# A change to a kernel

A Trainium2 kernel in Tile. Each change is traced through the code before it is run; then its result is given, and at the end why.

## The inputs

From the reference program:

~~~python
D_MODEL = 1024
BATCH = 1
SEQ = 2048
DEPTH = 1
DEC_BATCH = 1
DEC_SEQ = 32
PAST_LEN = 256
CHUNK = 64
N_PREV_CHUNKS = 8
BAND_CHUNKS = N_PREV_CHUNKS + 1
MIX_WIDTH = D_MODEL
A_WIDTH = MIX_WIDTH // 2
A_HEAD_DIM = 64
A_HEADS = A_WIDTH // A_HEAD_DIM
MAX_REL = 128
N_REL = 2 * MAX_REL + 1
B_WIDTH = MIX_WIDTH - A_WIDTH
B_HEAD_DIM = 64
B_HEADS = B_WIDTH // (2 * B_HEAD_DIM)
B_V_DIM = 2 * B_HEAD_DIM
ROPE_THETA = 500000.0
ROPE_DIM = B_HEAD_DIM // 4
EPS = 1e-6
Q_BLOCK = 128
IN_COLS = 4 * A_WIDTH + 4 * B_WIDTH
IN_SPLITS = tuple(int(v) for v in np.cumsum([A_WIDTH] * 4 + [B_WIDTH] * 4)[:-1])
kernel_name = "hybrid_chunkband_diffattn_stream_step"
_drawn_inputs = setup_inputs
def setup_inputs(seed: int = 0) -> dict:
    key = jax.random.key(seed)
    ks = jax.random.split(key, 17)
    a_keep = min(N_PREV_CHUNKS * CHUNK, PAST_LEN)
    nrm = lambda k, shape, sc: jax.random.normal(k, shape, jnp.float32) * sc
    return {
        'x_prompt': nrm(ks[0], (BATCH, SEQ, D_MODEL), 1.0),
        'x_sample': nrm(ks[1], (DEC_BATCH, DEC_SEQ, D_MODEL), 1.0),
        'cache_a_k': nrm(ks[2], (DEPTH, DEC_BATCH, a_keep, A_HEADS, A_HEAD_DIM), 1.0),
        'cache_a_v': nrm(ks[3], (DEPTH, DEC_BATCH, a_keep, A_HEADS, A_HEAD_DIM), 1.0),
        'cache_b_k': nrm(ks[4], (DEPTH, DEC_BATCH, PAST_LEN, B_HEADS, 2, B_HEAD_DIM), 1.0),
        'cache_b_v': nrm(ks[5], (DEPTH, DEC_BATCH, PAST_LEN, B_HEADS, B_V_DIM), 1.0),
        'norm_gain': 1.0 + nrm(ks[6], (DEPTH, D_MODEL), 0.05),
        'w_in': nrm(ks[7], (DEPTH, D_MODEL, IN_COLS), D_MODEL ** -0.5),
        'w_out': nrm(ks[8], (DEPTH, MIX_WIDTH, D_MODEL), MIX_WIDTH ** -0.5),
        'rel_bias': nrm(ks[9], (DEPTH, A_HEADS, N_REL), 0.1),
        'lambda_q1': nrm(ks[10], (DEPTH, B_HEAD_DIM), 0.1),
        'lambda_k1': nrm(ks[11], (DEPTH, B_HEAD_DIM), 0.1),
        'lambda_q2': nrm(ks[12], (DEPTH, B_HEAD_DIM), 0.1),
        'lambda_k2': nrm(ks[13], (DEPTH, B_HEAD_DIM), 0.1),
        'subln_gain': 1.0 + nrm(ks[14], (DEPTH, B_V_DIM), 0.05),
        'final_gain': 1.0 + nrm(ks[15], (D_MODEL,), 0.05),
    }
def setup_inputs(seed=0):
    import zlib
    import numpy as np
    out = dict(_drawn_inputs(seed))
    spreads = {}
    factors = {'rel_bias': 21.615, 'lambda_q1': 8.0, 'subln_gain': 3.574, 'lambda_q2': 3.622}
    for name, (base, spread) in spreads.items():
        noise = np.random.default_rng([zlib.crc32(name.encode()), seed]).standard_normal(out[name].shape)
        drawn = base * np.exp(spread * noise) if base else spread * noise
        out[name] = __import__('jax').numpy.asarray(drawn.astype(out[name].dtype))
    for name, factor in factors.items():
        out[name] = (out[name] * factor).astype(out[name].dtype)
    return out
~~~

## The kernel

This version passes the check below.

~~~python
from contextlib import ExitStack
import concourse.bass as bass
import concourse.tile as tile
from concourse import mybir
from concourse.masks import make_identity
from concourse._compat import with_exitstack
F32 = mybir.dt.float32
F32R = mybir.dt.float32r
AF = mybir.ActivationFunctionType
ALU = mybir.AluOpType
AX = mybir.AxisListType
P = 128
D = 1024
SEQ = 2048
NS = 32
PAST = 256
KT = D // P
NT = SEQ // P
NCH = NT // 2
EPS = 1e-6
LAMBDA_INIT = 0.2
NEG = -1.0e30
BAND = 640
SK = PAST + NS
@with_exitstack
def hybrid_step(
    ctx: ExitStack,
    tc: tile.TileContext,
    x_p: bass.AP,
    x_s: bass.AP,
    cak: bass.AP,
    cav: bass.AP,
    cbk: bass.AP,
    cbv: bass.AP,
    norm_gain: bass.AP,
    w_in: bass.AP,
    w_out: bass.AP,
    bias_p: bass.AP,
    bias_s: bass.AP,
    lams: bass.AP,
    subln: bass.AP,
    final_gain: bass.AP,
    rope_c: bass.AP,
    rope_s: bass.AP,
    y_p: bass.AP,
    y_s: bass.AP,
    akp: bass.AP,
    avp: bass.AP,
    bkp: bass.AP,
    bvp: bass.AP,
    aks: bass.AP,
    avs: bass.AP,
    bks: bass.AP,
    bvs: bass.AP,
):
    nc = tc.nc
    PE, DVE, ACT, POOL, SP = nc.tensor, nc.vector, nc.scalar, nc.gpsimd, nc.sync
    x_pv = x_p.rearrange("b s d -> (b s) d")
    x_sv = x_s.rearrange("b s d -> (b s) d")
    y_pv = y_p.rearrange("b s d -> (b s) d")
    y_sv = y_s.rearrange("b s d -> (b s) d")
    cakv = cak.rearrange("l b s h e -> (l b s) (h e)")
    cavv = cav.rearrange("l b s h e -> (l b s) (h e)")
    cbkv = cbk.rearrange("l b s h m e -> (l b s) (h m e)")
    cbvv = cbv.rearrange("l b s h e -> (l b s) (h e)")
    akpv = akp.rearrange("l b s h e -> (l b s) (h e)")
    avpv = avp.rearrange("l b s h e -> (l b s) (h e)")
    bkpv = bkp.rearrange("l b s h m e -> (l b s) (h m e)")
    bvpv = bvp.rearrange("l b s h e -> (l b s) (h e)")
    aksv = aks.rearrange("l b s h e -> (l b s) (h e)")
    avsv = avs.rearrange("l b s h e -> (l b s) (h e)")
    bksv = bks.rearrange("l b s h m e -> (l b s) (h m e)")
    bvsv = bvs.rearrange("l b s h e -> (l b s) (h e)")
    const = ctx.enter_context(tc.tile_pool(name="const", bufs=1))
    pool = ctx.enter_context(tc.tile_pool(name="work", bufs=2))
    psum = ctx.enter_context(tc.tile_pool(name="ps", bufs=1, space=bass.MemoryType.PSUM))
    dram = ctx.enter_context(tc.tile_pool(name="scratch", bufs=1, space=bass.MemoryType.DRAM))
    def e_tile(name):
        return pool.tile([P, 512], F32, name=name, tag="e", bufs=13)
    def big_tile(name):
        return pool.tile([P, 1024], F32, name=name, tag="big", bufs=3)
    def st_tile(name, n, bufs=4):
        return pool.tile([P, n], F32, name=name, tag=name, bufs=bufs)
    def s_psum():
        return psum.tile([P, 2, 512], F32, name="s_ps", tag="s", bufs=2)
    def t_psum():
        return psum.tile([P, 512], F32, name="t_ps", tag="t", bufs=2)
    def o_psum():
        return psum.tile([P, 512], F32, name="o_ps", tag="o", bufs=1)
    def z_psum():
        return psum.tile([P, 512], F32, name="z_ps", tag="z", bufs=1)
    ACT.preload_act_table_set("natural_log_exp_and_others")
    ident = const.tile([P, P], F32, name="ident")
    make_identity(nc, ident)
    onesd = const.tile([P, P], F32, name="onesd")
    DVE.memset(onesd, 1.0 / P)
    eps_t = const.tile([P, 1], F32, name="eps_t")
    DVE.memset(eps_t, EPS)
    one_t = const.tile([P, 1], F32, name="one_t")
    DVE.memset(one_t, 1.0)
    ropec = const.tile([P, NT + 1, 16], F32, name="ropec")
    ropes = const.tile([P, NT + 1, 16], F32, name="ropes")
    gcol = const.tile([P, 1], F32, name="gcol")
    nlam = const.tile([P, 1], F32, name="nlam")
    bsm = const.tile([NS, 2, SK], F32, name="bsm")
    hTs = const.tile([P, KT, 2 * NS], F32R, name="hTs")
    oTs = const.tile([P, KT, 2 * NS], F32R, name="oTs")
    qh = [const.tile([P, 2, 256], F32R, name=f"qh{i}") for i in range(2)]
    ql = [const.tile([P, 2, 256], F32R, name=f"ql{i}") for i in range(2)]
    for t in ql:
        POOL.memset(t[64:128, 0, :].bitcast(F32), 0.0)
        POOL.memset(t[0:64, 1, :].bitcast(F32), 0.0)
    p3h = [const.tile([P, 5, P], F32R, name=f"p3h{i}") for i in range(2)]
    p3l = [const.tile([P, 5, P], F32R, name=f"p3l{i}") for i in range(2)]
    for t in p3h + p3l:
        POOL.memset(t[:, 0, :].bitcast(F32), 0.0)
        POOL.memset(t[:, 4, :].bitcast(F32), 0.0)
    qzs = const.tile([P, 2, NS], F32, name="qzs")
    POOL.memset(qzs, 0.0)
    hT_d = [dram.tile([P, 2, KT, P], F32R, name=f"hTd{t}", tag=f"hTd{t}") for t in range(NT)]
    oT_d = [dram.tile([P, 2, KT, P], F32R, name=f"oTd{t}", tag=f"oTd{t}") for t in range(NT)]
    def small_loads():
        SP.dma_start(out=ropec, in_=rope_c)
        SP.dma_start(out=ropes, in_=rope_s)
        SP.dma_start(out=gcol, in_=subln)
        DVE.tensor_scalar(gcol, gcol, 1.0 - LAMBDA_INIT, 0.0, ALU.mult, ALU.add)
        lt = e_tile("lt")
        lv = lt[:, 0:256].rearrange("p (a e) -> p a e", a=4)
        SP.dma_start(out=lt[:, 0:256], in_=lams.broadcast_to([P, 256]))
        lp = lt[:, 256:384].rearrange("p (a e) -> p a e", a=2)
        DVE.tensor_tensor(lp, lv[:, 0:4:2, :], lv[:, 1:4:2, :], ALU.mult)
        ls = st_tile("ls", 2, 1)
        DVE.tensor_reduce(ls, lp, AX.X, ALU.add)
        le = st_tile("le", 2, 1)
        ACT.activation(le, ls, AF.Exp)
        DVE.scalar_tensor_tensor(nlam, le[:, 1:2], LAMBDA_INIT, le[:, 0:1], ALU.subtract, ALU.subtract)
        SP.dma_start(out=aksv[0:PAST - NS, :], in_=cakv[NS:PAST, :])
        SP.dma_start(out=avsv[0:PAST - NS, :], in_=cavv[NS:PAST, :])
    def load_w(wsrc, tags=("whi", "wlo")):
        his, los = [], []
        for k in range(KT):
            raw = pool.tile([P, 512], F32, name="wraw", tag="wraw", bufs=2)
            SP.dma_start(out=raw, in_=wsrc[k])
            hi = pool.tile([P, 512], F32R, name="whi", tag=tags[0], bufs=9)
            lo = pool.tile([P, 512], F32R, name="wlo", tag=tags[1], bufs=9)
            POOL.tensor_scalar(hi, raw, 1.0, 0.0, ALU.mult, ALU.add)
            POOL.tensor_tensor(lo, raw, hi.bitcast(F32), ALU.subtract)
            his.append(hi)
            los.append(lo)
        return his, los
    def rstd_of(ss, n, rows=P, newton=True):
        v = st_tile("rv", 1)
        DVE.tensor_scalar(v[0:rows], ss[0:rows], 1.0 / n, EPS, ALU.mult, ALU.add)
        ln = st_tile("rln", 1)
        ACT.activation(ln[0:rows], v[0:rows], AF.Ln)
        r = st_tile("rr", 1)
        ACT.activation(r[0:rows], ln[0:rows], AF.Exp, scale=-0.5)
        q = st_tile("rq", 1)
        DVE.scalar_tensor_tensor(q[0:rows], r[0:rows], r[0:rows, 0:1], v[0:rows], ALU.mult, ALU.mult)
        DVE.tensor_scalar(q[0:rows], q[0:rows], -0.5, 1.5, ALU.mult, ALU.add)
        r2 = st_tile("rr2", 1)
        DVE.tensor_tensor(r2[0:rows], r[0:rows], q[0:rows], ALU.mult)
        return r2
    def norm_rows(src, rows, gain_t, junk):
        xt = big_tile("xt")
        SP.dma_start(out=xt[0:rows], in_=src)
        ss = st_tile("ss0", 1)
        ACT.activation(junk[0:rows], xt[0:rows], AF.Square, accum_out=ss[0:rows])
        r = rstd_of(ss, D, rows)
        DVE.scalar_tensor_tensor(xt[0:rows], xt[0:rows], r[0:rows, 0:1], gain_t[0:rows], ALU.mult, ALU.mult)
        return xt
    def ht_tile():
        return pool.tile([P, 2, KT, P], F32R, name="hT", tag="hT", bufs=3)
    def make_hT(t, gain_t):
        hT = ht_tile()
        h = norm_rows(x_pv[t * P:(t + 1) * P, :], P, gain_t, hT[:, 1].rearrange("p k t -> p (k t)"))
        for g in range(2):
            tp = t_psum()
            for j in range(4):
                k = 4 * g + j
                PE.transpose(out=tp[:, j * P:(j + 1) * P], in_=h[:, k * P:(k + 1) * P], identity=ident)
            tv = tp.rearrange("p (k t) -> p k t", k=4)
            ACT.copy(out=hT[:, 0, 4 * g:4 * g + 4, :], in_=tv)
            DVE.tensor_tensor(hT[:, 1, 4 * g:4 * g + 4, :], tv, hT[:, 0, 4 * g:4 * g + 4, :].bitcast(F32), ALU.subtract)
        SP.dma_start(out=hT_d[t].bitcast(F32), in_=hT.bitcast(F32))
        return hT
    def make_hTs(gain_t):
        h = norm_rows(x_sv, NS, gain_t, ht_tile()[:, 1].rearrange("p k t -> p (k t)"))
        tp = t_psum()
        for k in range(KT):
            PE.transpose(out=tp[:, k * NS:(k + 1) * NS], in_=h[0:NS, k * P:(k + 1) * P], identity=ident[0:NS, 0:NS])
        tv = tp[:, 0:KT * NS].rearrange("p (k t) -> p k t", k=KT)
        ACT.copy(out=hTs[:, :, 0:NS], in_=tv)
        DVE.tensor_tensor(hTs[:, :, NS:2 * NS], tv, hTs[:, :, 0:NS].bitcast(F32), ALU.subtract)
    def load_T(src):
        hT = ht_tile()
        SP.dma_start(out=hT[:, 0].bitcast(F32), in_=src[:, 0].bitcast(F32))
        SP.dma_start(out=hT[:, 1].bitcast(F32), in_=src[:, 1].bitcast(F32))
        return hT
    def project(hT, W, zp):
        his, los = W
        for k in range(KT):
            PE.matmul(zp, hT[:, 0, k, :], his[k], start=(k == 0), stop=False)
            PE.matmul(zp, hT[:, 0, k, :], los[k], start=False, stop=False)
            PE.matmul(zp, hT[:, 1, k, :], his[k], start=False, stop=(k == KT - 1))
    def project_s(T, W, zp):
        his, los = W
        for k in range(KT):
            PE.matmul(zp[0:2 * NS], T[:, k, :], his[k], start=(k == 0), stop=False)
            PE.matmul(zp[0:2 * NS], T[:, k, :], los[k], start=False, stop=(k == KT - 1))
    def rope(zv, ct, st, rows, n):
        ta = pool.tile([P, 2, 4, 16], F32, name="ropet", tag="ropet", bufs=2)
        tb = pool.tile([P, 2, 4, 16], F32, name="ropeu", tag="ropeu", bufs=2)
        tav, tbv = ta[0:rows, 0:n], tb[0:rows, 0:n]
        sh = [rows, n, 4, 16]
        DVE.tensor_tensor(tav, zv[:, :, :, 0:16], ct.unsqueeze(2).broadcast_to(sh), ALU.mult)
        sh = [rows, n, 4, 8]
        DVE.tensor_tensor(tbv[:, :, :, 0:8], zv[:, :, :, 8:16], st[:, :, 0:8].unsqueeze(2).broadcast_to(sh), ALU.mult)
        DVE.tensor_tensor(tbv[:, :, :, 8:16], zv[:, :, :, 0:8], st[:, :, 8:16].unsqueeze(2).broadcast_to(sh), ALU.mult)
        DVE.tensor_tensor(zv[:, :, :, 0:16], tav, tbv, ALU.add)
    def silu(g, rows, n):
        gt_full = pool.tile([P, 2, P], F32, name="gate", tag="gate", bufs=2)
        ga_full = pool.tile([P, 2, P], F32, name="gabs", tag="gabs", bufs=1)
        gt, ga = gt_full[0:rows, 0:n], ga_full[0:rows, 0:n]
        ACT.activation(ga, g, AF.Abs)
        ACT.activation(ga, ga, AF.Exp, scale=-1.0)
        ACT.activation(ga, ga, AF.Ln, bias=one_t[0:rows])
        DVE.scalar_tensor_tensor(ga, g, 0.0, ga, ALU.min, ALU.subtract)
        ACT.activation(ga, ga, AF.Exp)
        POOL.tensor_tensor(gt, g, ga, ALU.mult)
        return gt_full
    parity = [0]
    def chunk_qkv(u, isB, c, hTs2, W):
        z = pool.tile([P, 2, 512], F32, name="z", tag="z", bufs=2)
        for tt in range(2):
            zp = z_psum()
            project(hTs2[tt], W, zp)
            ACT.copy(out=z[:, tt, :], in_=zp)
        i = u % 4
        if isB:
            zr = z[:, :, 0:256].rearrange("p t (g e) -> p t g e", g=4)
            rope(zr, ropec[:, 2 * c:2 * c + 2, :], ropes[:, 2 * c:2 * c + 2, :], P, 2)
        for tt in range(2):
            t = 2 * c + tt
            if isB:
                SP.dma_start(out=bkpv[t * P:(t + 1) * P, i * P:(i + 1) * P], in_=z[:, tt, 128:256])
                SP.dma_start(out=bvpv[t * P:(t + 1) * P, i * P:(i + 1) * P], in_=z[:, tt, 256:384])
            elif t >= 12:
                r0 = (t - 12) * P
                SP.dma_start(out=akpv[r0:r0 + P, i * P:(i + 1) * P], in_=z[:, tt, 128:256])
                SP.dma_start(out=avpv[r0:r0 + P, i * P:(i + 1) * P], in_=z[:, tt, 256:384])
        tp = t_psum()
        for tt in range(2):
            PE.transpose(out=tp[:, tt * P:(tt + 1) * P], in_=z[:, tt, 128:256], identity=ident)
            PE.transpose(out=tp[:, 256 + tt * P:256 + (tt + 1) * P], in_=z[:, tt, 0:128], identity=ident)
        ks = pool.tile([P, 2, 256], F32R, name="ks", tag="ks", bufs=9)
        tk, tq = tp[:, 0:256], tp[:, 256:512]
        par = parity[0]
        parity[0] ^= 1
        QH, QL = qh[par], ql[par]
        lo_, hi_ = slice(0, 64), slice(64, 128)
        ACT.copy(out=ks[lo_, 0, :], in_=tk[lo_])
        ACT.copy(out=ks[hi_, 1, :], in_=tk[hi_])
        DVE.tensor_tensor(ks[hi_, 0, :], tk[lo_], ks[lo_, 0, :].bitcast(F32), ALU.subtract)
        DVE.tensor_tensor(ks[lo_, 1, :], tk[hi_], ks[hi_, 1, :].bitcast(F32), ALU.subtract)
        ACT.activation(QH[lo_, 0, :], tq[lo_], AF.Copy, scale=0.125)
        ACT.activation(QH[hi_, 0, :], tq[lo_], AF.Copy, scale=0.125)
        ACT.activation(QH[lo_, 1, :], tq[hi_], AF.Copy, scale=0.125)
        ACT.activation(QH[hi_, 1, :], tq[hi_], AF.Copy, scale=0.125)
        DVE.scalar_tensor_tensor(QL[lo_, 0, :], tq[lo_], 0.125, QH[lo_, 0, :].bitcast(F32), ALU.mult, ALU.subtract)
        DVE.scalar_tensor_tensor(QL[hi_, 1, :], tq[hi_], 0.125, QH[hi_, 1, :].bitcast(F32), ALU.mult, ALU.subtract)
        vt = pool.tile([P, 2, 2, P], F32R, name="vt", tag="vt", bufs=9)
        zv = z[:, :, 256:384]
        if isB:
            vh, vl = vt[:, :, 0, :], vt[:, :, 1, :]
            POOL.tensor_scalar(vh, zv, 1.0, 0.0, ALU.mult, ALU.add)
            DVE.tensor_tensor(vl, zv, vh.bitcast(F32), ALU.subtract)
        else:
            for m in range(2):
                src = zv[:, :, 64 * m:64 * m + 64]
                vh = vt[:, :, m, 64 * m:64 * m + 64]
                vl = vt[:, :, m, 64 - 64 * m:128 - 64 * m]
                POOL.tensor_scalar(vh, src, 1.0, 0.0, ALU.mult, ALU.add)
                DVE.tensor_tensor(vl, src, vh.bitcast(F32), ALU.subtract)
        gate = silu(z[:, :, 384:512], P, 2)
        return ks, vt, QH, QL, gate
    def qk(sp_ap, QH, QL, ks, m, tt):
        qs = slice(tt * P, (tt + 1) * P)
        PE.matmul(sp_ap, QH[:, m, qs], ks[:, m, :], start=True, stop=False)
        PE.matmul(sp_ap, QL[:, m, qs], ks[:, m, :], start=False, stop=True)
    p3n = [0]
    def split_p(blocks, kind):
        tp = t_psum()
        for i, b in enumerate(blocks):
            PE.transpose(out=tp[:, i * P:(i + 1) * P], in_=b, identity=ident)
        if kind == "full":
            ph = pool.tile([P, 512], F32R, name="ph", tag="ph", bufs=2)
            pl = pool.tile([P, 512], F32R, name="pl", tag="pl", bufs=2)
            ACT.copy(out=ph, in_=tp)
            DVE.tensor_tensor(pl, tp, ph.bitcast(F32), ALU.subtract)
            return [(t[:, 0:256], t[:, 256:512]) for t in (ph, pl)]
        j = p3n[0]
        p3n[0] ^= 1
        ph, pl = p3h[j], p3l[j]
        tv = tp[:, 0:384].rearrange("p (b t) -> p b t", b=3)
        ACT.copy(out=ph[:, 1:4, :], in_=tv)
        DVE.tensor_tensor(pl[:, 1:4, :], tv, ph[:, 1:4, :].bitcast(F32), ALU.subtract)
        if kind == "diag":
            return [(t[:, 1:3, :], t[:, 0:4:3, :]) for t in (ph, pl)]
        return [(t[:, 1:5:3, :], t[:, 2:4, :]) for t in (ph, pl)]
    def finish_o(u, c, gate, o_src, isB):
        gp = t_psum()
        for tt in range(2):
            PE.transpose(out=gp[:, tt * P:(tt + 1) * P], in_=gate[:, tt, :], identity=ident)
        og = pool.tile([P, 256], F32, name="og", tag="og", bufs=2)
        DVE.tensor_tensor(og, o_src, gp[:, 0:256], ALU.mult)
        oT = pool.tile([P, 2, 256], F32R, name="oT", tag="oT", bufs=2)
        ACT.copy(out=oT[:, 0, :], in_=og)
        POOL.tensor_tensor(oT[:, 1, :], og, oT[:, 0, :].bitcast(F32), ALU.subtract)
        for tt in range(2):
            SP.dma_start(out=oT_d[2 * c + tt][:, :, u, :].bitcast(F32), in_=oT[:, :, tt * P:(tt + 1) * P].bitcast(F32))
    def subnorm(ob, n):
        sq = pool.tile([P, 256], F32, name="sq", tag="sq", bufs=1)
        op, vp = ob[:, 0:n], ob[:, 256:256 + n]
        ACT.activation(sq[:, 0:n], op, AF.Square)
        PE.matmul(vp, onesd, sq[:, 0:n], start=True, stop=True)
        rs = pool.tile([P, 256], F32, name="rs", tag="rs", bufs=1)
        ACT.activation(rs[:, 0:n], vp, AF.Ln, bias=eps_t)
        ACT.activation(rs[:, 0:n], rs[:, 0:n], AF.Exp, scale=-0.5)
        on = pool.tile([P, 256], F32, name="on", tag="on", bufs=1)
        DVE.scalar_tensor_tensor(on[:, 0:n], op, gcol[:, 0:1], rs[:, 0:n], ALU.mult, ALU.mult)
        return on
    def softmax_diff(nb, nmx, sm, rows=P):
        a = st_tile("da", 8, 3)
        av = a.rearrange("p (m b) -> p m b", m=2)[0:rows, :, 0:nb]
        r = st_tile("dr", 2)
        if nb == 1:
            DVE.reciprocal(av, sm)
            DVE.tensor_scalar(av[:, 1], av[:, 1], nlam[0:rows, 0:1], 0.0, ALU.mult, ALU.add)
            return av
        nm = st_tile("dn", 2)
        DVE.tensor_reduce(nm[0:rows], nmx, AX.X, ALU.min)
        f = st_tile("df", 8)
        fv = f.rearrange("p (m b) -> p m b", m=2)[0:rows, :, 0:nb]
        DVE.tensor_tensor(fv, nm[0:rows].unsqueeze(2).broadcast_to([rows, 2, nb]), nmx, ALU.subtract)
        ACT.activation(fv, fv, AF.Exp)
        fs = st_tile("dfs", 8)
        fsv = fs.rearrange("p (m b) -> p m b", m=2)[0:rows, :, 0:nb]
        DVE.tensor_tensor(fsv, fv, sm, ALU.mult)
        DVE.tensor_reduce(r[0:rows], fsv, AX.X, ALU.add)
        DVE.reciprocal(r[0:rows], r[0:rows])
        DVE.tensor_scalar(r[0:rows, 1:2], r[0:rows, 1:2], nlam[0:rows, 0:1], 0.0, ALU.mult, ALU.add)
        DVE.tensor_tensor(av, fv, r[0:rows].unsqueeze(2).broadcast_to([rows, 2, nb]), ALU.mult)
        return av
    def attn_b(u, c, kss, vts, QH, QL, gate):
        attn = []
        vts = list(vts)
        for tt in range(2):
            t = 2 * c + tt
            nk = (t + 1) * P
            nb = (nk + 511) // 512
            nmx = st_tile("nmx", 8, 3).rearrange("p (m b) -> p m b", m=2)
            sm = st_tile("sm", 8, 3).rearrange("p (m b) -> p m b", m=2)
            es = []
            for b in range(nb):
                w = min(512, nk - b * 512)
                sp = s_psum()
                for m in range(2):
                    for j in range((w + 255) // 256):
                        qk(sp[:, m, j * 256:(j + 1) * 256], QH, QL, kss[2 * b + j], m, tt)
                if b == nb - 1:
                    DVE.memset(sp[0:64, :, w - 64:w], NEG)
                DVE.tensor_reduce(nmx[:, :, b], sp[:, :, 0:w], AX.X, ALU.max, negate=True)
                eb = []
                for m in range(2):
                    e = e_tile("e")
                    ACT.activation(e[:, 0:w], sp[:, m, 0:w], AF.Exp, bias=nmx[:, m, b:b + 1], accum_out=sm[:, m, b:b + 1])
                    eb.append(e)
                es.append((eb, w))
            av = softmax_diff(nb, nmx[:, :, 0:nb], sm[:, :, 0:nb])
            row = []
            for b, (eb, w) in enumerate(es):
                POOL.tensor_scalar(eb[0][:, 0:w], eb[0][:, 0:w], av[:, 0, b:b + 1], 0.0, ALU.mult, ALU.add)
                DVE.scalar_tensor_tensor(eb[1][:, 0:w], eb[1][:, 0:w], av[:, 1, b:b + 1], eb[0][:, 0:w], ALU.mult, ALU.add)
                row.append(eb[1])
            attn.append(row)
        yield
        def blk(tt, kt):
            return attn[tt][kt // 4][:, (kt % 4) * P:(kt % 4 + 1) * P]
        op = o_psum()
        for kp in range(c + 1):
            k0, k1 = 2 * kp, 2 * kp + 1
            if kp < c:
                pts = split_p([blk(0, k0), blk(1, k0), blk(0, k1), blk(1, k1)], "full")
            else:
                pts = split_p([blk(0, k0), blk(1, k0), blk(1, k1)], "diag")
            for kk in range(2):
                first, last = (kp == 0 and kk == 0), (kp == c and kk == 1)
                vh, vl = vts[kp][:, kk, 0, :], vts[kp][:, kk, 1, :]
                PE.matmul(op[:, 0:256], vh, pts[0][kk], start=first, stop=False)
                PE.matmul(op[:, 0:256], vl, pts[0][kk], start=False, stop=False)
                PE.matmul(op[:, 0:256], vh, pts[1][kk], start=False, stop=last)
        on = subnorm(op, 256)
        finish_o(u, c, gate, on, True)
    def attn_a(u, c, kss, vts, QH, QL, gate, bias):
        c0 = max(0, c - 2)
        vts = list(vts)
        rows = {}
        for m in range(2):
            for tt in range(2):
                t = 2 * c + tt
                k0 = max(0, t - 4)
                w = (t - k0 + 1) * P
                s0 = (k0 - 2 * c0) * P
                b0 = (k0 - t + 4) * P
                sp = s_psum().rearrange("p a b -> p (a b)")
                for cc in range(c0, c + 1):
                    o = (cc - c0) * 256
                    qk(sp[:, o:o + 256], QH, QL, kss[cc], m, tt)
                nmx = st_tile("nma", 1, 6)
                e = big_tile("ea")
                ev = e[:, 0:w]
                mx = st_tile("mxa", 1, 6)
                DVE.tensor_tensor_reduce(ev, sp[:, s0:s0 + w], bias[:, m, b0:b0 + w], 1.0, NEG, ALU.add, ALU.max, mx)
                DVE.tensor_scalar(nmx, mx, -1.0, 0.0, ALU.mult, ALU.add)
                sm = st_tile("sma", 1, 6)
                ACT.activation(ev, ev, AF.Exp, bias=nmx, accum_out=sm)
                DVE.reciprocal(sm, sm)
                POOL.tensor_scalar(ev, ev, sm[:, 0:1], 0.0, ALU.mult, ALU.add)
                rows[m, tt] = (e, k0)
        yield
        op = o_psum()
        for m in range(2):
            def blk(tt, kt):
                e, k0 = rows[m, tt]
                return e[:, (kt - k0) * P:(kt - k0 + 1) * P]
            oc = slice(m * 256, (m + 1) * 256)
            for cc in range(c0, c + 1):
                k0, k1 = 2 * cc, 2 * cc + 1
                if cc == c:
                    pts = split_p([blk(0, k0), blk(1, k0), blk(1, k1)], "diag")
                elif cc == c - 2:
                    pts = split_p([blk(0, k0), blk(0, k1), blk(1, k1)], "first")
                else:
                    pts = split_p([blk(0, k0), blk(1, k0), blk(0, k1), blk(1, k1)], "full")
                for kk in range(2):
                    first, last = (cc == c0 and kk == 0), (cc == c and kk == 1)
                    v = vts[cc][:, kk, m, :]
                    PE.matmul(op[:, oc], v, pts[0][kk], start=first, stop=False)
                    PE.matmul(op[:, oc], v, pts[1][kk], start=False, stop=last)
        ot = pool.tile([P, 256], F32, name="on", tag="on", bufs=1)
        lo_, hi_ = slice(0, 64), slice(64, 128)
        ACT.copy(out=ot[lo_], in_=op[hi_, 0:256])
        ACT.copy(out=ot[hi_], in_=op[lo_, 256:512])
        DVE.tensor_tensor(ot[lo_], op[lo_, 0:256], ot[lo_], ALU.add)
        DVE.tensor_tensor(ot[hi_], op[hi_, 256:512], ot[hi_], ALU.add)
        finish_o(u, c, gate, ot, False)
    def sample_unit(u, isB, W):
        i = u % 4
        cols = slice(i * P, (i + 1) * P)
        ck, cv = (cbkv, cbvv) if isB else (cakv, cavv)
        kv = e_tile("kvs").rearrange("p (a t e) -> p a t e", a=2, t=2)
        SP.dma_start(out=kv[:, 0], in_=ck[:, cols].rearrange("(t p) e -> p t e", p=P))
        SP.dma_start(out=kv[:, 1], in_=cv[:, cols].rearrange("(t p) e -> p t e", p=P))
        if not isB:
            SP.dma_start(out=bsm, in_=bias_s[:, 2 * i:2 * i + 2, :])
        zp = z_psum()
        project_s(hTs, W, zp)
        zs = e_tile("zs")
        ACT.copy(out=zs[0:NS], in_=zp[NS:2 * NS])
        DVE.tensor_tensor(zs[0:NS], zp[0:NS], zs[0:NS], ALU.add)
        if isB:
            rope(zs[0:NS, 0:256].rearrange("p (t g e) -> p t g e", t=1, g=4), ropec[0:NS, NT:NT + 1, :], ropes[0:NS, NT:NT + 1, :], NS, 1)
            SP.dma_start(out=bksv[:, cols], in_=zs[0:NS, 128:256])
            SP.dma_start(out=bvsv[:, cols], in_=zs[0:NS, 256:384])
        else:
            SP.dma_start(out=aksv[PAST - NS:PAST, cols], in_=zs[0:NS, 128:256])
            SP.dma_start(out=avsv[PAST - NS:PAST, cols], in_=zs[0:NS, 256:384])
        gate = silu(zs[0:NS, 384:512].rearrange("p (t e) -> p t e", t=1), NS, 1)
        yield
        tp = t_psum()
        for j in range(2):
            PE.transpose(out=tp[:, j * P:(j + 1) * P], in_=kv[:, 0, j, :], identity=ident)
        PE.transpose(out=tp[:, 256:288], in_=zs[0:NS, 128:256], identity=ident[0:NS, 0:NS])
        PE.transpose(out=tp[:, 288:320], in_=zs[0:NS, 0:128], identity=ident[0:NS, 0:NS])
        PE.transpose(out=tp[:, 320:352], in_=gate[0:NS, 0, :], identity=ident[0:NS, 0:NS])
        kT = e_tile("kTs")
        ACT.copy(out=kT[:, 0:SK], in_=tp[:, 0:SK])
        ACT.copy(out=kT[:, SK:SK + NS], in_=tp[:, 320:352])
        ACT.activation(qzs[0:64, 0, :], tp[0:64, 288:320], AF.Copy, scale=0.125)
        ACT.activation(qzs[64:128, 1, :], tp[64:128, 288:320], AF.Copy, scale=0.125)
        sp = s_psum()
        for m in range(2):
            PE.matmul(sp[0:NS, m, 0:SK], qzs[:, m, :], kT[:, 0:SK], start=True, stop=True)
        nmx = st_tile("nmx", 8, 3).rearrange("p (m b) -> p m b", m=2)
        sm = st_tile("sm", 8, 3).rearrange("p (m b) -> p m b", m=2)
        es = []
        for m in range(2):
            e = e_tile("es")
            ev = e[0:NS, 0:SK]
            src = sp[0:NS, m, 0:SK]
            if not isB:
                DVE.tensor_tensor(ev, src, bsm[:, m, :], ALU.add)
                src = ev
            DVE.tensor_reduce(nmx[0:NS, m, 0:1], src, AX.X, ALU.max, negate=True)
            ACT.activation(ev, src, AF.Exp, bias=nmx[0:NS, m, 0:1], accum_out=sm[0:NS, m, 0:1])
            es.append(ev)
        smv = sm[0:NS, :, 0:1]
        op = o_psum()
        if isB:
            av = softmax_diff(1, nmx[0:NS, :, 0:1], smv, NS)
            POOL.tensor_scalar(es[0], es[0], av[:, 0, 0:1], 0.0, ALU.mult, ALU.add)
            DVE.scalar_tensor_tensor(es[1], es[1], av[:, 1, 0:1], es[0], ALU.mult, ALU.add)
            ps = [es[1]]
        else:
            DVE.reciprocal(smv, smv)
            for m in range(2):
                POOL.tensor_scalar(es[m], es[m], sm[0:NS, m, 0:1], 0.0, ALU.mult, ALU.add)
            ps = es
        tp2 = t_psum()
        for m, e in enumerate(ps):
            for j in range(3):
                w = min(P, SK - j * P)
                PE.transpose(out=tp2[0:w, (3 * m + j) * NS:(3 * m + j + 1) * NS], in_=e[:, j * P:j * P + w], identity=ident[0:NS, 0:NS])
        pT = e_tile("pTs")
        npb = 3 * len(ps)
        for m in range(len(ps)):
            ACT.copy(out=pT[:, 3 * m * NS:(3 * m + 2) * NS], in_=tp2[:, 3 * m * NS:(3 * m + 2) * NS])
            ACT.copy(out=pT[0:NS, (3 * m + 2) * NS:(3 * m + 3) * NS], in_=tp2[0:NS, (3 * m + 2) * NS:(3 * m + 3) * NS])
        for m in range(len(ps)):
            for j in range(3):
                rhs = pT[:, (3 * m + j) * NS:(3 * m + j + 1) * NS]
                oc = slice(m * NS, (m + 1) * NS)
                if j < 2:
                    PE.matmul(op[:, oc], kv[:, 1, j, :], rhs, start=(j == 0), stop=False)
                else:
                    PE.matmul(op[:, oc], zs[0:NS, 256:384], rhs[0:NS], start=False, stop=True)
        og = pool.tile([P, 256], F32, name="og", tag="og", bufs=2)
        gT = kT[:, SK:SK + NS]
        if isB:
            on = subnorm(op, NS)
            DVE.tensor_tensor(og[:, 0:NS], on[:, 0:NS], gT, ALU.mult)
        else:
            DVE.tensor_tensor(og[0:64, 0:NS], op[0:64, 0:NS], gT[0:64], ALU.mult)
            DVE.tensor_tensor(og[64:128, 0:NS], op[64:128, NS:2 * NS], gT[64:128], ALU.mult)
        ACT.copy(out=oTs[:, u, 0:NS], in_=og[:, 0:NS])
        DVE.tensor_tensor(oTs[:, u, NS:2 * NS], og[:, 0:NS], oTs[:, u, 0:NS].bitcast(F32), ALU.subtract)
    small_loads()
    gain_t = big_tile("gain_t")
    SP.dma_start(out=gain_t, in_=norm_gain.broadcast_to([P, D]))
    order = [4, 0, 5, 1, 6, 2, 7, 3]
    pend = None
    pend_s = None
    steps = [(n, c) for n in range(len(order)) for c in range(NCH)]
    def get_hT(i):
        if i >= len(steps):
            return None
        n, c = steps[i]
        if n == 0:
            return [make_hT(2 * c + tt, gain_t) for tt in range(2)]
        return [load_T(hT_d[2 * c + tt]) for tt in range(2)]
    Ws = {0: load_w(w_in[order[0] // 4, order[0] % 4])}
    hTn = get_hT(0)
    for i, (n, c) in enumerate(steps):
        u = order[n]
        isB = u >= 4
        W = Ws[n]
        if c == 0:
            kss, vts = [], []
            bias = None
            if not isB:
                bias = pool.tile([P, 2, BAND], F32, name="bias", tag="bias", bufs=1)
                SP.dma_start(out=bias, in_=bias_p[:, 2 * u:2 * u + 2, :])
                POOL.memset(bias[0:64, :, BAND - 64:BAND], NEG)
                POOL.memset(bias[64:128, :, 0:64], NEG)
        ks, vt, QH, QL, gate = chunk_qkv(u, isB, c, hTn, W)
        kss.append(ks)
        vts.append(vt)
        hTn = get_hT(i + 1)
        if n == 0 and c == NCH - 1:
            make_hTs(gain_t)
        for _ in pend or ():
            pass
        for _ in pend_s or ():
            pass
        pend_s = None
        pend = attn_b(u, c, kss, vts, QH, QL, gate) if isB else attn_a(u, c, kss, vts, QH, QL, gate, bias)
        next(pend)
        if not isB and c >= 2:
            kss[c - 2] = vts[c - 2] = None
        if c == NCH - 1:
            pend_s = sample_unit(u, isB, W)
            next(pend_s)
            if n + 1 < len(order):
                v = order[n + 1]
                Ws[n + 1] = load_w(w_in[v // 4, v % 4])
    W0 = load_w(w_out[0])
    W1 = load_w(w_out[1], ("ks", "vt"))
    for _ in pend:
        pass
    for _ in pend_s:
        pass
    fg = big_tile("fg")
    SP.dma_start(out=fg, in_=final_gain.broadcast_to([P, D]))
    for t in range(NT + 1):
        rows = P if t < NT else NS
        yt = [e_tile("y0"), e_tile("y1")]
        oT = load_T(oT_d[t]) if t < NT else None
        ss = st_tile("ss", 2)
        for half, W in enumerate((W0, W1)):
            cs = slice(half * 512, (half + 1) * 512)
            y = yt[half][0:rows]
            SP.dma_start(out=y, in_=x_pv[t * P:(t + 1) * P, cs] if t < NT else x_sv[:, cs])
            zp = z_psum() if half else o_psum()
            if t < NT:
                project(oT, W, zp)
            else:
                project_s(oTs, W, zp)
                ys = e_tile("ys")
                ACT.copy(out=ys[0:NS], in_=zp[NS:2 * NS])
                DVE.tensor_tensor(y, y, ys[0:NS], ALU.add)
            DVE.tensor_tensor(y, zp[0:rows], y, ALU.add)
            sq = e_tile("sqf")
            ACT.activation(sq[0:rows], y, AF.Square, accum_out=ss[0:rows, half:half + 1])
        s1 = st_tile("ss1", 1)
        DVE.tensor_tensor(s1[0:rows], ss[0:rows, 0:1], ss[0:rows, 1:2], ALU.add)
        r = rstd_of(s1, D, rows)
        dst = y_pv[t * P:(t + 1) * P, :] if t < NT else y_sv
        for half in range(2):
            cs = slice(half * 512, (half + 1) * 512)
            y = yt[half][0:rows]
            DVE.scalar_tensor_tensor(y, y, r[0:rows, 0:1], fg[0:rows, cs], ALU.mult, ALU.mult)
            SP.dma_start(out=dst[:, cs], in_=y)
_INS = ['x_prompt', 'x_sample', 'cache_a_k', 'cache_a_v', 'cache_b_k', 'cache_b_v', 'norm_gain', 'w_in', 'w_out',
        'bias_p', 'bias_s', 'lams', 'subln', 'final_gain', 'rope_c', 'rope_s']
_OUTS = [((1, 2048, 1024), 'float32'), ((1, 32, 1024), 'float32'),
         ((1, 1, 512, 8, 64), 'float32'), ((1, 1, 512, 8, 64), 'float32'),
         ((1, 1, 2048, 4, 2, 64), 'float32'), ((1, 1, 2048, 4, 128), 'float32'),
         ((1, 1, 256, 8, 64), 'float32'), ((1, 1, 256, 8, 64), 'float32'),
         ((1, 1, 32, 4, 2, 64), 'float32'), ((1, 1, 32, 4, 128), 'float32')]
def _layout(inputs):
    import numpy as np
    a = {k: np.asarray(v) for k, v in inputs.items()}
    w = a['w_in'][0].reshape(KT, P, 2, 4, 4, P)
    r = {k: a[k] for k in ('x_prompt', 'x_sample', 'cache_a_k', 'cache_a_v', 'cache_b_k', 'cache_b_v', 'norm_gain')}
    r['w_in'] = w.transpose(2, 4, 0, 1, 3, 5).reshape(2, 4, KT, P, 512)
    r['w_out'] = a['w_out'][0].reshape(KT, P, 2, 512).transpose(2, 0, 1, 3)
    rb = a['rel_bias'][0]
    idx = np.clip(np.arange(P)[:, None] + 512 - np.arange(BAND)[None, :], -128, 128) + 128
    r['bias_p'] = rb[:, idx].transpose(1, 0, 2)
    idx = np.clip(PAST + np.arange(NS)[:, None] - np.arange(SK)[None, :], -128, 128) + 128
    r['bias_s'] = rb[:, idx].transpose(1, 0, 2)
    r['lams'] = np.concatenate([a['lambda_q1'], a['lambda_k1'], a['lambda_q2'], a['lambda_k2']], axis=1)
    r['subln'] = a['subln_gain'].reshape(P, 1)
    r['final_gain'] = a['final_gain'].reshape(1, D)
    inv = (500000.0 ** (-np.arange(0, 16, 2) / 16)).astype(np.float32)
    pos = np.zeros((NT + 1, P), np.float32)
    pos[:NT] = np.arange(SEQ).reshape(NT, P)
    pos[NT, :NS] = PAST + np.arange(NS)
    ang = (pos[:, :, None] * inv).astype(np.float64)
    c, s = np.cos(ang).astype(np.float32), np.sin(ang).astype(np.float32)
    r['rope_c'] = np.concatenate([c, c], axis=2).transpose(1, 0, 2)
    r['rope_s'] = np.concatenate([-s, s], axis=2).transpose(1, 0, 2)
    return r
def kernel(**inputs):
    import numpy as _np
    import concourse.bacc as _bacc
    import concourse.tile as _tile
    from concourse import mybir as _mybir
    from concourse.bass_utils import run_bass_kernel_spmd as _run
    laid = _layout(inputs)
    nc = _bacc.Bacc("TRN2", target_bir_lowering=False, num_devices=1)
    arrays, args = {}, []
    for name in _INS:
        a = _np.ascontiguousarray(laid[name])
        arrays[f"in_{name}_dram"] = a
        args.append(nc.dram_tensor(f"in_{name}_dram", a.shape, _mybir.dt.from_np(a.dtype), kind="ExternalInput").ap())
    for i, (shape, dtype) in enumerate(_OUTS):
        dt = _mybir.dt.from_np(_np.dtype(dtype))
        args.append(nc.dram_tensor(f"out_{i}_dram", shape, dt, kind="ExternalOutput").ap())
    with _tile.TileContext(nc) as tc:
        hybrid_step(tc, *args)
    r = _run(nc, [arrays], core_ids=[0])
    return tuple(r.results[0][f"out_{i}_dram"] for i in range(len(_OUTS)))
~~~

## The check

Each version is built for the chip and then run in the instruction-level simulator with its race detector on. The run must end, and the outputs must be finite and agree with the reference within bounds. A version can fail by a data race, a semaphore race, a deadlock, NaN or inf, wrong values, a read of memory that it has not written, or a refusal by the build. The simulator fills memory that was never written with NaN and refuses most reads of bytes that still belong to an earlier tile. Tile gives a tile its slot at its first write; tiles of one tag take their slots in the order in which the code first writes them, while other ready work may be reordered; a deadlock over slots is found when the kernel is built.

## Change 1, to the kernel above

~~~diff
--- before.py
+++ after.py
@@ -102,7 +102,6 @@
     ropes = const.tile([P, NT + 1, 16], F32, name="ropes")
     gcol = const.tile([P, 1], F32, name="gcol")
     nlam = const.tile([P, 1], F32, name="nlam")
-    bsm = const.tile([NS, 2, SK], F32, name="bsm")
     hTs = const.tile([P, KT, 2 * NS], F32R, name="hTs")
     oTs = const.tile([P, KT, 2 * NS], F32R, name="oTs")
     qh = [const.tile([P, 2, 256], F32R, name=f"qh{i}") for i in range(2)]
@@ -144,7 +143,7 @@
             hi = pool.tile([P, 512], F32R, name="whi", tag=tags[0], bufs=9)
             lo = pool.tile([P, 512], F32R, name="wlo", tag=tags[1], bufs=9)
             POOL.tensor_scalar(hi, raw, 1.0, 0.0, ALU.mult, ALU.add)
-            POOL.tensor_tensor(lo, raw, hi.bitcast(F32), ALU.subtract)
+            DVE.tensor_tensor(lo, raw, hi.bitcast(F32), ALU.subtract)
             his.append(hi)
             los.append(lo)
         return his, los
@@ -459,14 +458,9 @@
         i = u % 4
         cols = slice(i * P, (i + 1) * P)
         ck, cv = (cbkv, cbvv) if isB else (cakv, cavv)
-        kv = e_tile("kvs").rearrange("p (a t e) -> p a t e", a=2, t=2)
-        SP.dma_start(out=kv[:, 0], in_=ck[:, cols].rearrange("(t p) e -> p t e", p=P))
-        SP.dma_start(out=kv[:, 1], in_=cv[:, cols].rearrange("(t p) e -> p t e", p=P))
-        if not isB:
-            SP.dma_start(out=bsm, in_=bias_s[:, 2 * i:2 * i + 2, :])
         zp = z_psum()
         project_s(hTs, W, zp)
-        zs = e_tile("zs")
+        zs = pool.tile([P, 512], F32, name="zs", tag="zs", bufs=1)
         ACT.copy(out=zs[0:NS], in_=zp[NS:2 * NS])
         DVE.tensor_tensor(zs[0:NS], zp[0:NS], zs[0:NS], ALU.add)
         if isB:
@@ -478,6 +472,13 @@
             SP.dma_start(out=avsv[PAST - NS:PAST, cols], in_=zs[0:NS, 256:384])
         gate = silu(zs[0:NS, 384:512].rearrange("p (t e) -> p t e", t=1), NS, 1)
         yield
+        kv = e_tile("kvs").rearrange("p (a t e) -> p a t e", a=2, t=2)
+        SP.dma_start(out=kv[:, 0], in_=ck[:, cols].rearrange("(t p) e -> p t e", p=P))
+        SP.dma_start(out=kv[:, 1], in_=cv[:, cols].rearrange("(t p) e -> p t e", p=P))
+        if not isB:
+            bsm = [e_tile("bs0"), e_tile("bs1")]
+            for m in range(2):
+                SP.dma_start(out=bsm[m][0:NS, 0:SK], in_=bias_s[:, 2 * i + m, :])
         tp = t_psum()
         for j in range(2):
             PE.transpose(out=tp[:, j * P:(j + 1) * P], in_=kv[:, 0, j, :], identity=ident)
@@ -500,7 +501,7 @@
             ev = e[0:NS, 0:SK]
             src = sp[0:NS, m, 0:SK]
             if not isB:
-                DVE.tensor_tensor(ev, src, bsm[:, m, :], ALU.add)
+                DVE.tensor_tensor(ev, src, bsm[m][0:NS, 0:SK], ALU.add)
                 src = ev
             DVE.tensor_reduce(nmx[0:NS, m, 0:1], src, AX.X, ALU.max, negate=True)
             ACT.activation(ev, src, AF.Exp, bias=nmx[0:NS, m, 0:1], accum_out=sm[0:NS, m, 0:1])
@@ -577,23 +578,23 @@
         kss.append(ks)
         vts.append(vt)
         hTn = get_hT(i + 1)
-        if n == 0 and c == NCH - 1:
+        if n == 0 and c == NCH - 3:
             make_hTs(gain_t)
+        if c == NCH - 1 and n + 1 < len(order):
+            v = order[n + 1]
+            Ws[n + 1] = load_w(w_in[v // 4, v % 4])
         for _ in pend or ():
             pass
-        for _ in pend_s or ():
-            pass
-        pend_s = None
+        if c == 0:
+            for _ in pend_s or ():
+                pass
         pend = attn_b(u, c, kss, vts, QH, QL, gate) if isB else attn_a(u, c, kss, vts, QH, QL, gate, bias)
         next(pend)
         if not isB and c >= 2:
             kss[c - 2] = vts[c - 2] = None
-        if c == NCH - 1:
+        if c == NCH - 2:
             pend_s = sample_unit(u, isB, W)
             next(pend_s)
-            if n + 1 < len(order):
-                v = order[n + 1]
-                Ws[n + 1] = load_w(w_in[v // 4, v % 4])
     W0 = load_w(w_out[0])
     W1 = load_w(w_out[1], ("ks", "vt"))
     for _ in pend:
~~~

### Trace

1. Hunks in order.
- `bsm` leaves `const` (2 x 288 x 4 = 2304 bytes per partition).
- `load_w`: `lo` moves from POOL to DVE. Tags `whi`, `wlo`, `wraw`, and for W1 `ks`, `vt`.
- `sample_unit`, first half: the `kvs` and bias loads go. `zs` gets its own tag `zs`, bufs=1 (2048 bytes).
- After `yield`: `kv` is allocated and loaded. `bsm` becomes two `e` tiles, each loaded at `[0:NS, 0:SK]`.
- The bias add reads `bsm[m][0:NS, 0:SK]`.
- Main loop: `make_hTs` at c=5 (NCH=8). `load_w` for n+1 at c=7 before the `pend` drain. `pend_s` is drained only at c=0, its reset to None is gone, and `sample_unit` starts at c=6.

2. Space. Constants lose 2304 bytes and `work` gains 2048, so SBUF does not grow. PSUM tags are unchanged.

3. The DVE subtraction. `DVE.tensor_tensor(lo, raw, hi.bitcast(F32), ALU.subtract)` has two SBUF inputs and an SBUF output, all starting at partition 0. The Trainium skill's VectorE page gives a hang rule only for two SBUF inputs that start in different quadrants. Here both start in quadrant 0, so this instruction is not of that kind. `hi` is written by POOL just before, a dependence through a tile, which Tile orders. The subtraction is still fp32, so the split `raw = hi + lo` holds.

4. Is `hTs` written before its new first read? Its writer is `make_hTs` in iteration c=5 of n=0, and its first reader is `project_s(hTs, W, zp)` in iteration c=6. It needs `gain_t`, loaded before the loop. Its `xt` takes one of three `big` slots: `gain_t` holds one, and xt12 and xt13 free theirs after their transposes. Its junk `ht_tile()` is the third `hT` slot beside tiles 12 and 13. Tiles 10 and 11 are released by the projections of chunk 5, traced earlier. `gain_t` is last used at i=6, where `get_hT(7)` makes tiles 14 and 15, before any `ea` tile of n=1. Closed.

5. Generator flow. n=0, c=0: `pend_s` is None. c=6: unit 4 is created and run to its yield. c=7: not drained. n=1, c=0: drained after `pend`. c=1..5: untouched. c=6: replaced by a new unit after the old one has finished. n=7, c=6: created, left alone at c=7, and drained by the final `for _ in pend_s`. Each of the eight units runs once to its end, and each `oTs[:, u, :]` is written before t=16 reads it. The `W` passed at c=6 is `Ws[n]`, the right weights.

6. Weights. Readers of `Ws[n]` are `project` in chunks 0..7 and `project_s` at c=6. The new `load_w` at c=7 follows `chunk_qkv(…7…)`, so every reader is traced before it. Of 9 `whi` slots 8 are held and one is free. The second new tile waits for the last read of `his[0]` in chunk 7, which does not depend on the new weights. At n=7 `n + 1 < len(order)` is false, and W0 follows the loop.

7. Tag `zs`, bufs=1. First write at c=6 of n, last read in the second half at c=0 of n+1, next write at c=6 of n+1. One live tile at a time. At n=7 the last reads are in the final drain and nothing waits for the slot.

8. Tag `gate`, bufs=2: can it lock? Code order is gate6, gate_s, gate7, gate0'. At c=6, gate5 has been read by its `finish_o`, so gate6 and gate_s fill both slots. In iteration 7 `POOL.tensor_tensor(gt, g, ga, ALU.mult)` for gate7 needs gate6 free, and gate6 is read by `finish_o` of pend6, traced later. Does pend6's second half need anything behind gate7?
- Its `t` tiles come after chunk 7's `tp`, which is freed by the `ks`, `QH` and `QL` copies, none touching gate7.
- Its `o`, `og`, `oT`, `ph`, `pl`, `on` tiles follow those of pend5, already traced.
- Stalled behind gate7 are only `gabs` (bufs=1) and z7. pend6 uses neither.
- The next `hT` loads and the `W` tiles wait on project 7, which ends in `ACT.copy` into z7, with z7 taking the slot of z5.
So pend6 finishes and gate7 is written. Then gate0' waits for gate7 through pend7's second half, in the same way. The old order already had gate7, gate_s, gate0' with that wait, one step later. Other ready work may pass a stalled first write, so no cycle forms.

9. Does the 4-row `ea` with three `big` slots close a cycle with step 8? The fourth row of attn_a at c=6 waits for an m=0 row, freed by the transposes of pend6's second half for m=0. Those need the `t` slot after chunk 7's `tp`. Chunk 7 writes `qh` and `ql` of the parity last read by chunk 5, already consumed, and no `ea` tile. The fourth row's `qk` needs an `s` slot: bufs=2, with earlier rows freeing theirs. No cycle.

10. Tag `e`, 13 slots. attn_b at c=7: the t=14 row writes 8 tiles and 4 of them are freed after the combination. The t=15 row adds 8, peak 12. After it 8 remain until pend7's second half. The sample's second half is traced after that drain, and writes kvs, bs0, bs1, kTs, es, es, pTs, 7 tiles at most. Each release lies in earlier code or in the unit itself. The old order held kvs and zs beside the 8, so pressure falls.

11. New operands. `bias_s[:, 2 * i + m, :]` has shape [32, 288], since the array is (32, 8, 288). For A units i = u, so heads 2u and 2u+1 match the old slice. The destination `[0:NS, 0:SK]` is [32, 288], written by DMA before the add, which reads exactly those bytes. `kv` is filled in both halves by two DMAs before the transposes. `ev` is another `e` tile, and `src` is PSUM, a single PSUM input.

12. W1 on tags `ks` and `vt` at the end. Six `vt` slots of nine can free before pend7's second half; vts[5..7] are read there. The seventh `lo` is now a stalled DVE write, and that second half needs DVE subtractions in `split_p`. Could it block them? A stalled first write does not hold other ready work. The `ea` case shows the same need in the given code: the fourth row's `DVE.tensor_tensor_reduce(ev, …)` waits for transposes and matmuls whose chain includes DVE subtractions traced later. The `lo` is scheduled once vts[5] is free, and `wraw` (bufs=2) is held only by it.

13. PSUM and state. `z` (bufs=1) runs chunk 6, sample, chunk 7, each read by ACT or DVE before reuse. Starting rows 0:64 of the bank with `start=(k == 0)` opens a fresh group with no other group open in that bank. `qzs`, `nmx`, `sm`, `sp` and `op` stay in the second half, at the same place relative to pend7 and the next attention.

14. Weighing. Steps 2 to 13 leave no fault. The riskiest new access is gate7's first write while gate_s sits unread in one of two slots. It is closed by `finish_o` of pend6, whose `PE.transpose(… in_=gate[:, tt, :] …)` needs nothing behind that write. The next risk is the stalled DVE `lo` of W1. The forecast is a pass, with the remaining doubt on a slot deadlock at build.

Verdict before the run: it passes the check (chance of passing: 87 in 100).

### Result

The version passed the check.

## Why change 1 passed

A near version deadlocked:

~~~text
DeadlockException: Deadlock detected!
Tile bias_7245 (needed by I-7246, InstDMACopy from kernel.py::573) is waiting for a slot of tag 'bias' (without tag= or offset=, a tile's tag is its name) of pool 'work' (bufs=1); all of that tag's slots are held by bias_2916.
Tile whi_4711 (needed by I-4713, InstTensorScalarPtr from kernel.py::146) is waiting for a slot of tag 'whi' (without tag= or offset=, a tile's tag is its name) of pool 'work' (bufs=9); all of that tag's slots are held by whi_2589, whi_2595, whi_2601, whi_2607, whi_2613, whi_2619, whi_2625, whi_2631, whi_4705.
[cut]
~~~

From that version to this one:

~~~diff
--- before.py
+++ after.py
@@ -103,5 +103,4 @@
     gcol = const.tile([P, 1], F32, name="gcol")
     nlam = const.tile([P, 1], F32, name="nlam")
-    bsm = const.tile([NS, 2, SK], F32, name="bsm")
     hTs = const.tile([P, KT, 2 * NS], F32R, name="hTs")
     oTs = const.tile([P, KT, 2 * NS], F32R, name="oTs")
@@ -460,12 +459,7 @@
         cols = slice(i * P, (i + 1) * P)
         ck, cv = (cbkv, cbvv) if isB else (cakv, cavv)
-        kv = e_tile("kvs").rearrange("p (a t e) -> p a t e", a=2, t=2)
-        SP.dma_start(out=kv[:, 0], in_=ck[:, cols].rearrange("(t p) e -> p t e", p=P))
-        SP.dma_start(out=kv[:, 1], in_=cv[:, cols].rearrange("(t p) e -> p t e", p=P))
-        if not isB:
-            SP.dma_start(out=bsm, in_=bias_s[:, 2 * i:2 * i + 2, :])
         zp = z_psum()
         project_s(hTs, W, zp)
-        zs = e_tile("zs")
+        zs = pool.tile([P, 512], F32, name="zs", tag="zs", bufs=1)
         ACT.copy(out=zs[0:NS], in_=zp[NS:2 * NS])
         DVE.tensor_tensor(zs[0:NS], zp[0:NS], zs[0:NS], ALU.add)
@@ -479,4 +473,11 @@
         gate = silu(zs[0:NS, 384:512].rearrange("p (t e) -> p t e", t=1), NS, 1)
         yield
+        kv = e_tile("kvs").rearrange("p (a t e) -> p a t e", a=2, t=2)
+        SP.dma_start(out=kv[:, 0], in_=ck[:, cols].rearrange("(t p) e -> p t e", p=P))
+        SP.dma_start(out=kv[:, 1], in_=cv[:, cols].rearrange("(t p) e -> p t e", p=P))
+        if not isB:
+            bsm = [e_tile("bs0"), e_tile("bs1")]
+            for m in range(2):
+                SP.dma_start(out=bsm[m][0:NS, 0:SK], in_=bias_s[:, 2 * i + m, :])
         tp = t_psum()
         for j in range(2):
@@ -501,5 +502,5 @@
             src = sp[0:NS, m, 0:SK]
             if not isB:
-                DVE.tensor_tensor(ev, src, bsm[:, m, :], ALU.add)
+                DVE.tensor_tensor(ev, src, bsm[m][0:NS, 0:SK], ALU.add)
                 src = ev
             DVE.tensor_reduce(nmx[0:NS, m, 0:1], src, AX.X, ALU.max, negate=True)
~~~

The place most likely to break is tag `e`, with `bufs=13`, once `sample_unit` starts at `c == NCH - 2` and is drained only at the next `c == 0`. Chunk 7's `attn_b` first half then runs while the sample unit is suspended. Row t=14 has nb=4 and writes 8 tiles, of which 4 remain after the combination. Row t=15 writes 8 more before its `softmax_diff` can run, so the peak is 12.

The near version had `kv = e_tile("kvs")` and `zs = e_tile("zs")` before `yield`. Both are read after it, so they stay live: 12 + 2 = 14 against 13. The eighth tile of row t=15 waits for a release that lies in later code, and the row's own releases need all its sums. The passing version uses `tag="zs", bufs=1` and allocates `kvs` after the yield, so the sample unit holds no `e` tile while chunk 7's first half runs.

The message names `bias_7245` behind `bias_2916` and `whi_4711` behind nine `whi` tiles; its `e` entry, if any, is cut. Those two are likely downstream waits, since the next units' loads need chunk progress. The rule that decides is the code's `bufs=13`, with the check's rules on slots. The DVE `lo` line is not among the differing lines.

On a chip. No chip run of this version is shown, and a pass in the simulator leaves that open.

The trace in hindsight. The forecast was right. Step 10 decided it, with 12 of 13 slots at the peak and no sample tile held beside them. It did not state that `kvs` and `zs` before the yield would make 14; step 14 ranked gate7 as riskiest instead. Step 10, "so pressure falls", is false of the peak, though the tiles held after chunk 7's first half do fall from 10 to 8: chunk 7's peak is 12 before and after, and an A unit's sample second half rises from 6 tiles to 7. Step 12, "`wraw` (bufs=2) is held only by it", is false: the eighth `lo` also waits on a `vt` slot and holds its own `wraw`, so both slots can be held. The pass settles the gate order and W1's stalled `lo` at build. Steps 8, 9 and 12 rested partly on the assumption that other ready work passes a stalled write.

To carry over. When a generator's first half is started earlier than the code that drains it, add every tile it keeps across `yield` to the peak of the work now traced in between, per tag, against `bufs`.
